# A change to a kernel

A Trainium2 kernel in Tile. Each change is traced through the code before it is run; then its result is given, and at the end why.

## The inputs

From the reference program:

~~~python
D_MODEL = 2048
BATCH = 1
SEQ = 256
DEPTH = 2
D_MIX = D_MODEL
GROUP_W = D_MIX // 4
LRU_W = GROUP_W
LRU_BLOCKS = 8
LRU_BLOCK_W = LRU_W // LRU_BLOCKS
LRU_CONV = 4
LRU_C = 8.0
ATT_HEADS = 8
ATT_KV_HEADS = 2
ATT_GROUP = ATT_HEADS // ATT_KV_HEADS
ATT_HEAD_DIM = GROUP_W // ATT_HEADS
ROPE_AXIS = ATT_HEAD_DIM // 2
ROPE_THETA = 10000.0
Q_BLOCK = 128
GRID_W = 64
HY_W = GROUP_W
HY_CONV = 3
HY_ORDER = 2
HY_BANDS = 8
HY_EMB = 2 * HY_BANDS + 1
HY_FFN = 64
HY_TARGET = 1e-2
HY_FAST_DECAY = 0.3
HY_SLOW_DECAY = 1.5
ML_HEADS = 4
ML_HEAD_DIM = GROUP_W // ML_HEADS
ML_CHUNK = 128
D_FF = -(-8 * D_MODEL // 768) * 256
EPS = 1e-6
IN_SIZES = (LRU_W, LRU_W, ATT_HEADS * ATT_HEAD_DIM, ATT_KV_HEADS * ATT_HEAD_DIM, ATT_KV_HEADS * ATT_HEAD_DIM, 3 * HY_W, GROUP_W, GROUP_W, GROUP_W, GROUP_W, 4 * ML_HEADS)
D_IN = sum(IN_SIZES)
kernel_name = 'hybrid_parallel_group_encoder'
~~~

The reference program's inputs, by name, type and shape:

~~~text
x: float32 [1, 256, 2048]
c: float32 [1, 2048]
w_in: float32 [2, 2048, 5392]
b_in: float32 [2, 5392]
w_out: float32 [2, 2048, 2048]
norm_mix_g: float32 [2, 2048]
norm_ffn_g: float32 [2, 2048]
ada_w: float32 [2, 2048, 12288]
ada_b: float32 [2, 12288]
lru_conv_w: float32 [2, 4, 512]
lru_conv_b: float32 [2, 512]
lru_wa: float32 [2, 2, 8, 64, 64]
lru_ba: float32 [2, 2, 512]
lru_wx: float32 [2, 2, 8, 64, 64]
lru_bx: float32 [2, 2, 512]
lru_lambda: float32 [2, 2, 512]
att_q_norm_g: float32 [2, 64]
att_k_norm_g: float32 [2, 64]
hy_conv_w: float32 [2, 3, 1536]
hy_conv_b: float32 [2, 1536]
hy_w1: float32 [2, 17, 64]
hy_b1: float32 [2, 64]
hy_w2: float32 [2, 64, 64]
hy_b2: float32 [2, 64]
hy_w3: float32 [2, 64, 2048]
hy_sin_freq: float32 [2, 64]
hy_decay: float32 [2, 2048]
hy_skip: float32 [2, 2, 512]
ml_norm_g: float32 [2, 512]
ffn_w1: float32 [2, 2048, 5632]
ffn_w3: float32 [2, 2048, 5632]
ffn_w2: float32 [2, 5632, 2048]
final_g: float32 [2048]
~~~

## The kernel

This version passes the check below. Parts that the changes do not touch are left out, as marked.

~~~python
import math
from contextlib import ExitStack
import numpy as np
import concourse.bacc as bacc
import concourse.bass as bass
import concourse.tile as tile
from concourse import mybir
from concourse.bass_utils import run_bass_kernel_spmd
F32 = mybir.dt.float32
F32R = mybir.dt.float32r
AF = mybir.ActivationFunctionType
ALU = mybir.AluOpType
AX = mybir.AxisListType
PSUM = bass.MemoryType.PSUM
P = 128
DEPTH = 2
D = 2048
T = 256
KT = D // P
DFF = 5632
FB = DFF // P
EPS = 1e-6
PARTS = ((0, 15), (15, 30), (30, 44))
BIG = 1e30
_W = dict(b_in=43, nmix=16, nffn=16, ada_b=96, lcw=16, lcb=4, lba=8, lbx=8, lam=8, qg=1, kg=1,
          hcw=36, hcb=12, skip=8, mlg=4, hb1=1, hb2=1, hsf=1, fin=16)
COL = {}
# ... lines 28 to 31 left out
NPAR = _o
_A_X, _A_G, _B_Q, _B_K, _B_V, _C_U, _D_Q, _D_K, _D_V, _D_O, _GATES = (
    0, 512, 1024, 1536, 1664, 1792, 3328, 3840, 4352, 4864, 5376)
def _in_columns():
    c = np.arange(P)
    blocks = []
    for half in range(2):
        for part in range(3):
            for i in range(2):
                blocks.append(_C_U + part * 512 + (half * 2 + i) * P + c)
    for base in (_D_Q, _D_K, _D_V):
        blocks += [base + i * P + c for i in range(4)]
# ... lines 44 to 50 left out
IN_BLOCKS = _in_columns()
GATE_ROWS = np.concatenate([np.arange(4), 32 + np.arange(4), 64 + np.arange(4), 96 + np.arange(4)])
GATE_COLS = np.concatenate([_GATES + np.arange(4), _GATES + 8 + np.arange(4),
                            _GATES + 4 + np.arange(4), _GATES + 12 + np.arange(4)])
def _out_rows():
    r = [1024 + np.arange(1024)]
    for i in range(4):
        r += [512 + 64 * i + np.arange(64), 512 + 64 * (i + 4) + np.arange(64)]
    return np.concatenate(r + [np.arange(512)])
OUT_ROWS = _out_rows()
def _constants():
# ... lines 62 to 84 left out
    col = np.tile(np.arange(64, dtype=f), T // 64)
    rope = np.zeros((P, 512), f)
    perm = np.zeros((P, P), f)
    for p in range(P):
        d = p % 64
        ang = (row if d < 32 else col) * inv[d % 16]
        rope[p, :T] = np.cos(ang)
        rope[p, T:] = np.sin(ang)
        if d % 32 < 16:
            perm[p + 16, p] = -1.0
        else:
            perm[p - 16, p] = 1.0
    c["rope"] = rope
    spread = np.zeros((P, 7, P), f)
    for i in range(5):
        spread[2 * i, i, :64] = 1.0
        spread[2 * i + 1, i, 64:] = 1.0
    c["perm"] = np.concatenate([perm, spread.reshape(P, -1)], axis=1)
    n = np.arange(T)
    fr = np.arange(T)
# ... lines 105 to 133 left out
def _layout(i):
# ... lines 135 to 149 left out
    def cols(v):
        return v.reshape(-1, P).T
    par = np.zeros((P, DEPTH, NPAR), np.float32)
    for l in range(DEPTH):
        def put(name, v):
            par[:v.shape[0], l, COL[name]:COL[name] + v.shape[1]] = v
# ... lines 156 to 163 left out
        put("lcb", cols(a["lru_conv_b"][l]))
        put("lba", cols(a["lru_ba"][l]))
        put("lbx", cols(a["lru_bx"][l]))
        put("lam", cols(a["lru_lambda"][l]))
        put("qg", np.tile(a["att_q_norm_g"][l], 2)[:, None])
        put("kg", np.tile(a["att_k_norm_g"][l], 2)[:, None])
        put("hcw", cols(a["hy_conv_w"][l]))
        put("hcb", cols(a["hy_conv_b"][l]))
        put("skip", cols(a["hy_skip"][l]))
        put("mlg", cols(a["ml_norm_g"][l]))
        put("hb1", a["hy_b1"][l][:, None])
        put("hb2", a["hy_b2"][l][:, None])
        put("hsf", a["hy_sin_freq"][l][:, None])
        put("fin", cols(a["final_g"]))
    o["par"] = par
    lg = np.zeros((DEPTH, P, 2, 2, 4, P), np.float32)
    for k, name in enumerate(("lru_wa", "lru_wx")):
        w = a[name]
        for b in range(8):
            h = 64 * (b % 2)
            lg[:, h:h + 64, k, :, b // 2, h:h + 64] = w[:, :, b].transpose(0, 2, 1, 3)
    o["lru_w"] = lg.reshape(DEPTH, P, 16 * P)
    hw = np.zeros((64, DEPTH, P), np.float32)
    hw[:17, :, :64] = a["hy_w1"].transpose(1, 0, 2)
    hw[:, :, 64:] = a["hy_w2"].transpose(1, 0, 2)
    o["hy_w"] = hw
    w3 = np.zeros((DEPTH, 4, 68, 512), np.float32)
    w3[:, :, :64] = a["hy_w3"].reshape(DEPTH, 64, 4, 512).transpose(0, 2, 1, 3)
    w3[:, 0, 64:] = a["hy_decay"].reshape(DEPTH, 4, 512)
    o["hy_w3"] = w3
    for k, v in _constants().items():
        o["k_" + k] = v
    return {k: np.ascontiguousarray(v) for k, v in o.items()}
IN_LEAD, OUT_LEAD, FFN_LEAD = 4, 5, 3
RATES = ((96 / 29, 32 / 14, 96 / 53), (64 / 29, 32 / 14, 0.0))
class Lazy:
    def __init__(self, n, make):
        self.n, self.make, self.made = n, make, []
    def __len__(self):
        return self.n
    def __getitem__(self, k):
        while len(self.made) <= k:
            self.made.append(self.make(len(self.made)))
        return self.made[k]
class Net:
    NRAW, NHL, NADA = 5, 3, 2
    BUFS = dict(h=16, y=16, p=4, s=11, e=5)
    TAGS = dict(h="h", w3="y", pl="s",
                dft="y", spec="y", sl="y", yc="y", yd="y", yb="y", ya="y", g="y", lr="y", li="y",
                he="s", hz="s", vt="s", hn="s", mask="s", gs="s", bs="s", ve="s", ht="s", hd="s",
                rope="s", perm="s", avt="s", aq="s", lw="s", xc="s", lh="s", lb="s",
                hsq="e", hs="e", ta="e", tb="e", me="e", pe="e", pt="e", lt="e")
    def __init__(self, ctx, tc, d):
        self.tc, self.nc, self.d = tc, tc.nc, d
        self.n = 0
        self.last = None
        e = ctx.enter_context
        self.cp = e(tc.tile_pool(name="cp", bufs=1))
        self.wp = e(tc.tile_pool(name="wp", bufs=self.NHL))
        self.sp = e(tc.tile_pool(name="sp", bufs=1))
        self.tp = e(tc.tile_pool(name="tp", bufs=5))
        self.yp = e(tc.tile_pool(name="yp", bufs=12))
        self.pa = e(tc.tile_pool(name="pa", bufs=3, space=PSUM))
        self.pm = e(tc.tile_pool(name="pm", bufs=5, space=PSUM))
        nc = self.nc
        self.par = self.cp.tile([P, DEPTH, NPAR], F32, name="par")
        nc.sync.dma_start(self.par, d["par"])
        self.ident = self.cp.tile([P, P], F32, name="ident")
        nc.sync.dma_start(self.ident, d["k_ident"])
        self.misc = self.cp.tile([P, 16], F32, name="misc")
        nc.sync.dma_start(self.misc, d["k_misc"])
        self.one = self.misc[:, 0:1]
    def nm(self, s):
        self.n += 1
        return f"{s}_{self.n}"
    def slot(self, s, dt=F32):
        tag = self.TAGS[s]
        return self.sp.tile([P, 512], dt, tag=tag, name=self.nm(s), bufs=self.BUFS[tag])
    def pair(self, s):
        return self.sp.tile([P, 1024], F32, tag="p", name=self.nm(s), bufs=self.BUFS["p"])
    def tmp(self, s, tag="tmp"):
        return self.tp.tile([P, T], F32, tag=tag, name=self.nm(s))
    def mtmp(self, s):
        return self.tmp(s, "mtmp")
    def tiny(self, n, s="v"):
        t = self.yp.tile([P, 20], F32, tag="tiny", name=self.nm(s))
        return t[:, :n]
    def bank(self, s="m"):
        return self.pm.tile([P, 512], F32, tag="m", name=self.nm(s))
    def pc(self, l, name, i=0, n=1):
        c = COL[name] + i
        return self.par[:, l, c:c + n]
    def load(self, dst, src):
        if self.last is None:
            self.nc.sync.dma_start(dst, src)
        else:
            with self.tc.issue_after(self.last):
                self.nc.sync.dma_start(dst, src)
    def weights(self, items):
        self.items = items
        self.n_dma = self.n_split = self.n_use = 0
        self.raw, self.hl = {}, {}
    def _load(self):
        ap, n = self.items[self.n_dma]
        t = self.wp.tile([P, 1024], F32, tag="raw", name=self.nm("raw"), bufs=self.NRAW)
        self.last = self.nc.sync.dma_start(t[:, :n], ap).ins
        self.raw[self.n_dma] = t
        self.n_dma += 1
    def _split(self):
        k = self.n_split
        n = self.items[k][1]
        t = self.raw.pop(k)
        with self.tc.high_priority(offset=1500):
            hi = self.wp.tile([P, 1024], F32R, tag="hi", name=self.nm("hi"))
            lo = self.wp.tile([P, 1024], F32R, tag="lo", name=self.nm("lo"))
            self.nc.scalar.activation(hi[:, :n], t[:, :n], AF.Copy)
            self.nc.vector.tensor_tensor(lo[:, :n], t[:, :n], hi[:, :n].bitcast(F32), ALU.subtract)
        self.hl[k] = (hi, lo)
        self.n_split += 1
    def fetch(self):
        k = self.n_use
        while self.n_dma < min(len(self.items), k + self.NRAW):
            self._load()
        while self.n_split < min(len(self.items), k + self.NHL):
            self._split()
    def next_weights(self):
        k = self.n_use
        self.fetch()
        self.n_use += 1
        return self.hl.pop(k)
    def abank(self):
        return self.pa.tile([P, 512], F32, tag="a", name=self.nm("a"))
    def product(self, banks, acts, m):
        mm = self.nc.tensor.matmul
        nk = len(acts)
        per = 8 // m
        for done in range(0, nk, per):
            use = [acts[done + i] for i in range(min(per, nk - done))]
            for ps in banks:
                hi, lo = self.next_weights()
                for i, a in enumerate(use):
                    for b in range(m):
                        o = ps[:, b * T:(b + 1) * T]
                        c = slice((i * m + b) * P, (i * m + b + 1) * P)
                        first = done + i == 0
                        last = done + i == nk - 1
                        mm(o, hi[:, c], a[:, :T], start=first and b == 0, stop=False, skip_group_check=True)
                        mm(o, hi[:, c], a[:, T:], start=False, stop=False, skip_group_check=True)
                        mm(o, lo[:, c], a[:, :T], start=False, stop=last, skip_group_check=True)
    def products(self, n, lead, acts):
        banks = [self.abank() if i < 3 else self.bank("a") for i in range(lead)]
        self.product(banks, acts, 2)
        yield from banks
        for _ in range(n - lead):
            ps = self.abank()
            self.product([ps], acts, 2)
            yield ps
    def split(self, dst, src):
        self.nc.scalar.activation(dst[:, :T], src, AF.Copy)
        self.nc.vector.tensor_tensor(dst[:, T:], src, dst[:, :T].bitcast(F32), ALU.subtract)
    def ada_init(self, order):
        nc = self.nc
        self.cb = self.cp.tile([P, D], F32, name="cb")
# ... lines 327 to 330 left out
        for i in range(4):
            nc.tensor.matmul(ps[i], self.misc[0:1, 0:1].to_broadcast([1, P]), row[:, i * 512:(i + 1) * 512], start=True, stop=True)
        for i in range(4):
            nc.scalar.activation(self.cb[:, i * 512:(i + 1) * 512], ps[i], AF.Copy)
        self.mod = [self.cp.tile([P, 96], F32, name=f"mod{l}") for l in range(DEPTH)]
        self.acc = [self.cp.tile([P, 96, 2], F32, name=f"acc{l}") for l in range(DEPTH)]
# ... lines 337 to 339 left out
    def ada(self, n, wide=False):
        nc = self.nc
        self.ada_left += n
        while self.ada_left >= 0.999 and self.ada_at < len(self.ada_items):
# ... lines 344 to 348 left out
            else:
                t = self.wp.tile([P, 1024], F32, tag="ada", name=self.nm("ada"), bufs=self.NADA)
# ... lines 351 to 355 left out
            if b // 16 not in (2, 5):
                nc.vector.scalar_tensor_tensor(self.mod[l][:, b:b + 1], self.acc[l][:, b, 0:1], self.acc[l][:, b, 1:2],
                                               self.pc(l, "ada_b", b), ALU.add, ALU.add)
            elif b % 16 == 15:
                m = self.mod[l][:, b - 15:b + 1]
                nc.vector.tensor_tensor(m, self.acc[l][:, b - 15:b + 1, 0], self.acc[l][:, b - 15:b + 1, 1], ALU.add)
                nc.vector.tensor_tensor(m, m, self.pc(l, "ada_b", b - 15, 16), ALU.add)
    def modc(self, l, j, k):
        b = j * 16 + k
        while self.ada_at <= self.ada_items.index((l, b | 15 if j in (2, 5) else b, 1)):
            self.ada(1, wide=l == 0 and j < 2)
        return self.mod[l][:, b:b + 1]
    def rsqrt(self, v, n):
        nc = self.nc
        r, a = self.tiny(n, "r"), self.tiny(n, "a")
        nc.scalar.activation(a, v, AF.Sqrt)
        nc.vector.reciprocal(r, a)
        b, c = self.tiny(n, "b"), self.tiny(n, "c")
        nc.vector.tensor_tensor(b, r, r, ALU.mult)
        nc.vector.scalar_tensor_tensor(b, b, -0.5, v, ALU.mult, ALU.mult)
        nc.vector.scalar_tensor_tensor(c, b, 1.5, r, ALU.add, ALU.mult)
        return c
    def square(self, k):
        nc = self.nc
        if k == 0:
            self.sq = self.cp.tile([P, T], F32, tag="sq", name=self.nm("sq"))
# ... lines 382 to 386 left out
        if k < KT - 2:
            nc.gpsimd.tensor_tensor(self.sq, self.sq, t, ALU.add)
        else:
            self.sqs.append(t)
    def rstd(self):
        nc = self.nc
        ps = self.bank("ss")
        for n, sq in enumerate(self.sqs):
            for tt in range(2):
                nc.tensor.matmul(ps[:, tt:tt + 1], sq[:, tt * P:(tt + 1) * P], self.one, start=n + tt == 0, stop=n == 2,
                                 skip_group_check=True)
        v, r = self.tiny(2), self.tiny(2)
        nc.vector.tensor_scalar(v, ps[:, :2], 1.0 / D, EPS, ALU.mult, ALU.add)
        nc.gpsimd.tensor_tensor(r, v, self.misc[:, 6:8], ALU.pow)
        pb = self.bank("rb")
        for tt in range(2):
            nc.tensor.transpose(pb[:, tt * P:(tt + 1) * P], r[:, tt:tt + 1].to_broadcast([P, P]), self.ident)
        return pb[:, :T]
    def norm(self, l, gname, jsh, jsc):
        nc = self.nc
        rb = self.rstd()
        def make(k):
            sc, sh = self.modc(l, jsc, k), self.modc(l, jsh, k)
            with self.tc.high_priority(offset=50):
                g = self.yp.tile([P, 1], F32, tag="g", name=self.nm("g"))
                nc.vector.scalar_tensor_tensor(g, sc, 1.0, self.pc(l, gname, k), ALU.add, ALU.mult)
                t = self.tmp("h")
                nc.vector.scalar_tensor_tensor(t, self.x[k], g, rb, ALU.mult, ALU.mult)
                h = self.slot("h", F32R)
                nc.scalar.activation(h[:, :T], t, AF.Identity, bias=sh)
                nc.vector.scalar_tensor_tensor(h[:, T:], t, sh, h[:, :T].bitcast(F32), ALU.add, ALU.subtract)
            return h
        return Lazy(KT, make)
    def dft(self):
        k = []
        for i in range(5):
            t = self.slot("dft")
            self.load(t, self.d["k_dft"][:, i])
            k.append(t)
        return k
    def sine(self, ps, b, sf):
        nc = self.nc
        z, n = self.mtmp("z"), self.mtmp("n")
        hi = float(np.float32(2 * math.pi))
# ... lines 431 to 438 left out
        nc.vector.tensor_scalar(z[q], z[q], 3.1415925, -3.1415925, ALU.min, ALU.max)
        h = self.mtmp("sin")
        nc.scalar.activation(h[q], z[q], AF.Sin)
        return h
    def filters(self):
        nc, d = self.nc, self.d
        ft = self.mtmp("feat")
        nc.sync.dma_start(ft[:17, :], d["k_feat"])
        w = self.cp.tile([64, DEPTH, P], F32, name="hw")
        nc.sync.dma_start(w, d["hy_w"])
        h = [ft[:17, :]] * DEPTH
        for c, n, b in ((0, 17, "hb1"), (64, 64, "hb2")):
            for l in range(DEPTH):
                ps = self.bank()
                nc.tensor.matmul(ps[:64, :T], w[:n, l, c:c + 64], h[l], start=True, stop=True)
                h[l] = self.sine(ps[:64, :T], self.pc(l, b), self.pc(l, "hsf"))[:64, :]
        return h
    def spectra(self, h):
# ... lines 457 to 459 left out
        self.kept = nc.dram_tensor("spectra", (DEPTH, 2, 2, 3, P, 512), F32, kind="Internal").ap()
# ... lines 461 to 468 left out
    def third(self, l):
        w3 = [self.slot("w3") for _ in range(4)]
        for q in range(4):
            self.nc.sync.dma_start(w3[q][:68, :], self.d["hy_w3"][l, q])
        dc = w3[0][64:68, :]
        self.nc.scalar.activation(dc, dc, AF.Abs)
        return w3
    def early(self, n):
        self.ada(min(n, 64 - self.ada_at), wide=True)
        k = min(self.ada_at // 4, KT)
        if k:
            self.h0[k - 1]
        if k >= 6 and not self.n_dma:
            self.fetch()
    def spectrum(self, l, o, dft, h2, w3):
        nc = self.nc
        hs = {}
        sq = self.slot("hsq")
        for dr in range(2):
            q = o * 2 + dr
            dec = self.bank()
            nc.tensor.matmul(dec, self.ident[64:68, 64 + q:65 + q].to_broadcast([4, P]), w3[0][64:68, :], start=True, stop=True)
            yield
            for tt in range(2):
                ps = self.bank()
                nc.tensor.matmul(ps, h2[:, tt * P:(tt + 1) * P], w3[q][:64, :], start=True, stop=True)
                e = self.slot("he")
                nc.scalar.activation(e, dec, AF.Exp, scale=self.misc[:, 4 + tt:5 + tt])
                nc.vector.tensor_tensor(e, ps, e, ALU.mult)
                hs[dr, tt] = e
                if dr == 0 and tt == 0:
                    nc.scalar.activation(sq, e, AF.Square)
                else:
                    s = self.slot("hs")
                    nc.scalar.activation(s, e, AF.Square)
                    nc.gpsimd.tensor_tensor(sq, sq, s, ALU.add)
                yield
        pl, mi = {}, {}
        for tt in range(2):
            f, b = hs[0, tt], hs[1, tt]
            m, mn = self.misc[:, 3 - 3 * tt:4 - 3 * tt], self.misc[:, 8 + tt:9 + tt]
            pl[tt], mi[tt] = self.slot("pl"), b
            nc.vector.scalar_tensor_tensor(pl[tt], b, m, f, ALU.mult, ALU.add)
            nc.vector.scalar_tensor_tensor(b, b, mn, f, ALU.mult, ALU.add)
            yield
        def tf(cols, src, tiles):
            ps = self.bank()
            for tt in range(2):
                nc.tensor.matmul(ps, cols(tt), src[tt], start=tt == 0, stop=tt == 1)
            for k, c in tiles:
                for hf in range(2):
                    if (k, hf) not in sl:
                        sl[k, hf] = self.slot("sl")
                    nc.scalar.activation(sl[k, hf][:, c * T:(c + 1) * T], ps[:, hf * T:(hf + 1) * T], AF.Copy)
        sl = {}
        tf(lambda tt: dft[tt][:, 0:P], pl, [(0, 0)])
# ... lines 525 to 535 left out
        for ci in range(4):
            nc.tensor.matmul(ps[:, ci:ci + 1], sq[:, ci * P:(ci + 1) * P], self.one, start=True, stop=True)
        v = self.tiny(4)
        nc.vector.tensor_scalar(v, ps[:, :4], EPS, None, ALU.add)
        self.rs[l][o] = self.rsqrt(v, 4)
        yield
    def spectra_of(self, l, hf):
        s = []
        for o in range(2):
            s.append([self.slot("spec") for _ in range(3)])
            for k in range(3):
                self.load(s[o][k], self.kept[l, hf, o, k])
        return s
    def taps(self, src, dst, w, b, left):
        nc = self.nc
        nc.scalar.activation(dst, src, AF.Identity, bias=b, scale=w[left])
        for j, wj in enumerate(w):
            s = left - j
            if s > 0:
                nc.vector.scalar_tensor_tensor(dst[:, s:], src[:, :T - s], wj, dst[:, s:], ALU.mult, ALU.add)
            elif s < 0:
                nc.vector.scalar_tensor_tensor(dst[:, :s], src[:, -s:], wj, dst[:, :s], ALU.mult, ALU.add)
    def hyena(self, l, hf, pv, dft, spec, rs):
        nc = self.nc
        z = []
        for part in range(3):
            dst = self.slot("hz")
            for ci in range(2):
                ch = part * 4 + hf * 2 + ci
                self.taps(pv[part][:, ci * T:(ci + 1) * T], dst[:, ci * T:(ci + 1) * T],
                          [self.pc(l, "hcw", j * 12 + ch) for j in range(3)], self.pc(l, "hcb", ch), 1)
            z.append(dst)
        cur = z[0]
        for o in range(2):
            pt = self.bank()
            for tt in range(2):
                for ci in range(2):
                    nc.tensor.transpose(pt[:, tt * T + ci * P:tt * T + (ci + 1) * P],
                                        cur[:, ci * T + tt * P:ci * T + (tt + 1) * P], self.ident)
            vt = self.slot("vt")
            nc.scalar.activation(vt, pt, AF.Copy)
            ys = []
            for i in range(2):
                pu = self.bank()
                for c, base in ((0, 0), (1, 2)):
                    for tt in range(2):
                        nc.tensor.matmul(pu[:, c * T:(c + 1) * T], dft[tt][:, (base + i) * P:(base + i + 1) * P],
                                         vt[:, tt * T:(tt + 1) * T], start=tt == 0, stop=tt == 1)
                ta, tb = self.slot("ta"), self.slot("tb")
                s0 = spec[o][0 if i == 0 else 2]
                nc.vector.tensor_tensor(ta, pu, s0, ALU.mult)
                if i == 0:
                    nc.vector.tensor_tensor(tb, pu, spec[o][1], ALU.mult)
                else:
                    v3 = lambda t: t.rearrange("p (a b) -> p a b", a=2)
                    nc.vector.tensor_tensor(v3(tb), v3(pu), v3(s0)[:, ::-1, :], ALU.mult)
                nc.gpsimd.tensor_tensor(ta[:, :T], ta[:, :T], ta[:, T:], ALU.subtract)
                nc.gpsimd.tensor_tensor(tb[:, :T], tb[:, :T], tb[:, T:], ALU.add)
                ys.append((ta, tb))
            py = self.bank()
            nxt = self.slot("hn")
            for ci in range(2):
                o_ = py[:, ci * T:(ci + 1) * T]
                for i in range(2):
                    for c in range(2):
                        nc.tensor.matmul(o_, ys[i][c][:, ci * P:(ci + 1) * P],
                                         dft[3 + i][:, c * T:(c + 1) * T], start=(i, c) == (0, 0), stop=(i, c) == (1, 1))
                n_ = nxt[:, ci * T:(ci + 1) * T]
                nc.scalar.activation(n_, cur[:, ci * T:(ci + 1) * T], AF.Copy, scale=self.pc(l, "skip", o * 4 + hf * 2 + ci))
                k = hf * 2 + ci
                nc.vector.scalar_tensor_tensor(n_, o_, rs[o][:, k:k + 1], n_, ALU.mult, ALU.add)
            nc.vector.tensor_tensor(nxt, nxt, z[1 + o], ALU.mult)
            cur = nxt
        out = []
        for ci in range(2):
            y = self.slot("yc", F32R)
            self.split(y, cur[:, ci * T:(ci + 1) * T])
            out.append(y)
        return out
    def attention(self, l, pq, pkv):
        nc = self.nc
        rope, perm = self.slot("rope"), [self.slot("perm"), self.slot("perm")]
        self.load(rope, self.d["k_rope"])
        for i in range(2):
            self.load(perm[i], self.d["k_perm"][:, i * 512:(i + 1) * 512])
        src = [pq[0][:, :T], pq[0][:, T:], pq[1][:, :T], pq[1][:, T:], pkv[:, :T]]
        pt = self.bank()
        for tt in range(2):
            nc.tensor.transpose(pt[:, tt * P:(tt + 1) * P], pkv[:, T + tt * P:T + (tt + 1) * P], self.ident)
        vt = self.slot("avt")
        nc.scalar.activation(vt[:, :T], pt[:, :T], AF.Copy)
        ps = self.bank()
        for i in range(5):
            sq = self.mtmp("asq")
            nc.scalar.activation(sq, src[i], AF.Square)
            for tt in range(2):
                c = tt * 10 + i * 2
                nc.tensor.matmul(ps[:, c:c + 2], sq[:, tt * P:(tt + 1) * P], self.misc[:, 1:3], start=True, stop=True)
        v = self.tiny(20)
        nc.vector.tensor_scalar(v, ps[:, :20], 1.0 / 64, EPS, ALU.mult, ALU.add)
        r = self.rsqrt(v, 20)
        ps = self.bank()
        for tt in range(2):
            nc.tensor.transpose(ps[:10, tt * P:(tt + 1) * P], r[:, tt * 10:tt * 10 + 10], self.ident)
        rt = self.mtmp("rt")
        nc.scalar.activation(rt[:10, :], ps[:10, :T], AF.Copy)
        rot = []
        for i in (4, 0, 1, 2, 3):
            pb = self.bank()
            nc.tensor.matmul(pb[:, :T], perm[(i + 1) // 4][:10, (i + 1) % 4 * P:((i + 1) % 4 + 1) * P], rt[:10, :],
                             start=True, stop=True)
            q, a = self.slot("aq"), self.mtmp("aa")
            nc.vector.scalar_tensor_tensor(q[:, :T], src[i], self.pc(l, "kg" if i == 4 else "qg"), pb[:, :T],
                                           ALU.mult, ALU.mult)
            pr = self.bank()
            nc.tensor.matmul(pr[:, :T], perm[0][:, :P], q[:, :T], start=True, stop=True)
            nc.vector.tensor_tensor(a, pr[:, :T], rope[:, T:], ALU.mult)
            nc.gpsimd.tensor_tensor(q[:, T:], q[:, :T], rope[:, :T], ALU.mult)
            nc.vector.tensor_tensor(q[:, :T], q[:, T:], a, ALU.add)
            rot.append(q)
        k, qs = rot[0], rot[1:]
        out = []
        for i in range(4):
            half = [slice(hh * 64, hh * 64 + 64) for hh in range(2)]
            sc, pe, pT = [], [], []
            for hh in range(2):
                sc.append(self.bank())
                for qt in range(2):
                    nc.tensor.matmul(sc[hh][:, qt * T:(qt + 1) * T], qs[i][half[hh], qt * P:(qt + 1) * P],
                                     k[half[hh], :T], start=True, stop=True)
            for hh in range(2):
                mx, sm = self.tiny(2), self.tiny(2)
                nc.vector.tensor_reduce(mx, sc[hh].rearrange("p (a b) -> p a b", a=2), AX.X, ALU.max)
                nc.vector.tensor_scalar(mx, mx, -0.125, None, ALU.mult)
                pe.append(self.slot("pe"))
                for qt in range(2):
                    c = slice(qt * T, (qt + 1) * T)
                    nc.scalar.activation(pe[hh][:, c], sc[hh][:, c], AF.Exp, bias=mx[:, qt:qt + 1], scale=0.125,
                                         accum_out=sm[:, qt:qt + 1])
                nc.vector.reciprocal(sm, sm)
                for qt in range(2):
                    c = slice(qt * T, (qt + 1) * T)
                    nc.vector.tensor_scalar(pe[hh][:, c], pe[hh][:, c], sm[:, qt:qt + 1], None, ALU.mult)
            for hh in range(2):
                pb = self.bank()
                for kt in range(2):
                    for qt in range(2):
                        nc.tensor.transpose(pb[:, kt * T + qt * P:kt * T + (qt + 1) * P],
                                            pe[hh][:, qt * T + kt * P:qt * T + (kt + 1) * P], self.ident)
                pT.append(self.slot("pt"))
                nc.scalar.activation(pT[hh], pb, AF.Copy)
            po = self.bank()
            for hh in range(2):
                for kt in range(2):
                    nc.tensor.matmul(po[half[hh], :T], vt[:, kt * P + hh * 64:kt * P + hh * 64 + 64],
                                     pT[hh][:, kt * T:(kt + 1) * T], start=kt == 0, stop=kt == 1)
            y = self.slot("yb", F32R)
            self.split(y, po[:, :T])
            out.append(y)
        return out
    def mlstm(self, l, pq, pk, pv, gates):
        nc = self.nc
        mask = self.slot("mask")
        self.load(mask, self.d["k_mask"])
        a, lf = self.mtmp("ga"), self.mtmp("lf")
        nc.scalar.activation(a, gates, AF.Abs)
        nc.scalar.activation(a, a, AF.Exp, scale=-1.0)
        nc.scalar.activation(a, a, AF.Ln, bias=1.0)
        nc.vector.scalar_tensor_tensor(lf, gates, 0.0, a, ALU.min, ALU.subtract)
        ps = self.bank()
        nc.tensor.matmul(ps[:64, :T], self.ident[64:, 64:], lf[64:, :], start=True, stop=True)
        gs, bs = self.slot("gs"), self.slot("bs")
        h64 = slice(0, 64)
        nc.scalar.activation(bs[h64, T:], ps[:64, :T], AF.Copy)
        b, c, g, m = bs[:, :T], gs[:, :T], gs[:, T:], bs[:, T:]
        f, r = slice(0, 32), slice(32, 64)
        one = self.mtmp("one")
        nc.gpsimd.memset(one, 1.0)
        nc.vector.tensor_tensor_scan(b[f], one[f], m[f], 0.0, ALU.mult, ALU.add)
        nc.vector.tensor_tensor_scan(b[r, ::-1], one[r], m[r, ::-1], 0.0, ALU.mult, ALU.add)
# ... lines 716 to 722 left out
        for tt in range(2):
            for j, s in enumerate((c, m)):
                o = (tt * 2 + j) * 64
                nc.tensor.transpose(ps[:, o:o + 64], s[h64, tt * P:(tt + 1) * P], self.ident[h64, h64])
        ce = self.mtmp("ce")
        nc.scalar.activation(ce, ps[:, :T], AF.Copy)
        ve = {}
        for tt in range(2):
            for hp in range(2):
                pt = self.bank()
                for j in range(2):
                    o = j * T + tt * P
                    nc.tensor.transpose(pt[:, j * P:(j + 1) * P], pv[hp][:, o:o + P], self.ident)
                v = self.slot("ve")
                v3 = v[:, :258].rearrange("p (a b) -> p a b", a=2)
                nc.scalar.activation(v3[:, :, :P], pt[:, :T].rearrange("p (a b) -> p a b", a=2), AF.Copy)
                nc.gpsimd.memset(v3[:, :, P:], 1.0)
                ve[tt, hp] = v
        ht = {}
        ss = self.tiny(8)
        for hp in range(2):
            pp = {}
            for j in range(2):
# ... lines 746 to 748 left out
                for s in range(2):
                    nc.tensor.matmul(st[:, s * T:(s + 1) * T], pk[hp][:, j * T + s * P:j * T + (s + 1) * P],
                                     pq[hp][:, cols], start=True, stop=True)
                for dr in range(2):
                    row = h + 32 * dr
                    gb = self.bank()
                    nc.tensor.matmul(gb[:, :T], self.ident[h64, row:row + 1].to_broadcast([64, P]), g[h64],
                                     start=True, stop=True)
                    e = self.slot("me")
                    w = ((slice(0, 256), slice(0, 256), 0, slice(0, 256)),
                         (slice(256, 384), slice(128, 256), 1, slice(0, 128))) if dr == 0 else (
                        (slice(0, 128), slice(0, 128), 0, slice(384, 512)),
                        (slice(128, 384), slice(0, 256), 1, slice(256, 512)))
# ... lines 762 to 769 left out
            for tt in range(2):
                den, rd = self.tiny(4), self.tiny(4)
                pn = [self.bank(), self.bank()]
                for dr in range(2):
                    for j in range(2):
                        if dr == 0:
                            src = [(0, 0)] if tt == 0 else [(0, 128), (1, 256)]
                        else:
                            src = [(0, 0), (1, 128)] if tt == 0 else [(1, 256)]
                        for n, (s, o) in enumerate(src):
                            nc.tensor.matmul(pn[dr][:, j * 129:j * 129 + 129], pp[j, dr][:, o:o + P],
                                             ve[s, hp][:, j * 129:j * 129 + 129], start=n == 0, stop=n == len(src) - 1)
                    cm = tt * P + 64 + 32 * dr + hp * 2
                    dn = pn[dr][:, :258].rearrange("p (a b) -> p a b", a=2)[:, :, P]
# ... lines 784 to 791 left out
                for j in range(2):
                    o = ht[tt, hp][:, j * P:(j + 1) * P]
                    nc.scalar.activation(o, pn[0][:, j * 129:j * 129 + P], AF.Copy, scale=rd[:, j:j + 1])
                    nc.vector.scalar_tensor_tensor(o, pn[1][:, j * 129:j * 129 + P], rd[:, 2 + j:3 + j], o,
                                                   ALU.mult, ALU.add)
                    s = self.mtmp("hsq")
                    k = tt * 4 + hp * 2 + j
                    nc.scalar.activation(s[:, :P], o, AF.Square, accum_out=ss[:, k:k + 1])
# ... lines 800 to 803 left out
        for hp in range(2):
            pb = self.bank()
            for tt in range(2):
                for j in range(2):
                    o = ht[tt, hp][:, j * P:(j + 1) * P]
                    k = tt * 4 + hp * 2 + j
                    nc.vector.tensor_scalar(o, o, r[:, k:k + 1], None, ALU.mult)
                    nc.tensor.transpose(pb[:, j * T + tt * P:j * T + (tt + 1) * P], o, self.ident)
            hn = self.slot("hd")
            for j in range(2):
                nc.scalar.activation(hn[:, j * T:(j + 1) * T], pb[:, j * T:(j + 1) * T], AF.Copy,
                                     scale=self.pc(l, "mlg", hp * 2 + j))
            out.append(hn)
        return out
    def softplus(self):
        nc = self.nc
        lam = self.cp.tile([P, DEPTH, 8], F32, name="lam")
        x, z, z2, s = (self.cp.tile([P, DEPTH, 8], F32, name=n) for n in ("sx", "sz", "sz2", "ss"))
        for l in range(DEPTH):
            nc.vector.tensor_copy(lam[:, l], self.pc(l, "lam", 0, 8))
        nc.scalar.activation(x, lam, AF.Abs)
        nc.scalar.activation(x, x, AF.Exp, scale=-1.0)
# ... lines 826 to 836 left out
        self.sp4 = self.cp.tile([P, DEPTH, 8], F32, name="sp4")
        self.sp8 = self.cp.tile([P, DEPTH, 8], F32, name="sp8")
        nc.vector.tensor_scalar(self.sp4, s, 4.0, None, ALU.mult)
        nc.vector.tensor_scalar(self.sp8, s, -8.0, None, ALU.mult)
    def rglru(self, l, px):
        nc = self.nc
        wg = [self.slot("lw") for _ in range(4)]
        for i in range(4):
            self.load(wg[i], self.d["lru_w"][l, :, i * 512:(i + 1) * 512])
        xc = []
        for i in range(2):
            t = self.slot("xc")
            for j in range(2):
                k = i * 2 + j
                self.taps(px[i][:, j * T:(j + 1) * T], t[:, j * T:(j + 1) * T],
                          [self.pc(l, "lcw", q * 4 + k) for q in range(4)], self.pc(l, "lcb", k), 2)
            xc.append(t)
        it = [(dr, i, j) for dr in range(2) for i in range(2) for j in range(2)]
        r, gi, th = ({(dr, i): self.slot(n) for dr in range(2) for i in range(2)} for n in ("lr", "li", "lt"))
        def cut(j):
            return slice(j * T, (j + 1) * T)
        for dr in range(2):
            for i in range(2):
                for g, t, bn in ((0, r, "lba"), (1, gi, "lbx")):
                    ps = self.bank()
                    for j in range(2):
                        k = i * 2 + j
                        nc.tensor.matmul(ps[:, cut(j)], wg[g * 2 + dr][:, k * P:(k + 1) * P], xc[i][:, cut(j)],
                                         start=True, stop=True)
                        nc.scalar.activation(t[dr, i][:, cut(j)], ps[:, cut(j)], AF.Sigmoid,
                                             bias=self.pc(l, bn, dr * 4 + k))
        for dr, i, j in it:
            k = dr * 4 + i * 2 + j
            nc.scalar.activation(th[dr, i][:, cut(j)], r[dr, i][:, cut(j)], AF.Tanh, scale=self.sp4[:, l, k:k + 1])
        for dr, i, j in it:
            k = dr * 4 + i * 2 + j
            nc.scalar.activation(r[dr, i][:, cut(j)], r[dr, i][:, cut(j)], AF.Exp, scale=self.sp8[:, l, k:k + 1])
        hs = [None, None]
        for dr in range(2):
            for i in range(2):
                a, s, u = r[dr, i], th[dr, i], gi[dr, i]
                nc.scalar.activation(s, s, AF.Sqrt)
                nc.vector.scalar_tensor_tensor(u, a, 1.0, u, ALU.add, ALU.mult)
                nc.gpsimd.tensor_tensor(s, s, xc[i], ALU.mult)
                nc.vector.tensor_tensor(u, u, s, ALU.mult)
                e = 0 if dr == 0 else T - 1
                nc.vector.memset(a.rearrange("p (a b) -> p a b", a=2)[:, :, e:e + 1], 0.0)
                if dr == 0:
                    hs[i] = self.slot("lh")
                    nc.vector.tensor_tensor_scan(hs[i], a, u, 0.0, ALU.mult, ALU.add)
                else:
                    hb = self.slot("lb")
                    nc.vector.tensor_tensor_scan(hb[:, ::-1], a[:, ::-1], u[:, ::-1], 0.0, ALU.mult, ALU.add)
                    nc.vector.tensor_tensor(hs[i], hs[i], hb, ALU.add)
        return hs
    def gated(self, h, g, s):
        out = []
        for i in range(2):
            self.nc.vector.tensor_tensor(h[i], h[i], g[i], ALU.mult)
            for j in range(2):
                y = self.slot(s, F32R)
                self.split(y, h[i][:, j * T:(j + 1) * T])
                out.append(y)
        return out
    def proj(self, l, h, blk, n, func=AF.Identity, scale=False):
        nc = self.nc
        out = []
        for i in range(n):
            ps = next(self.banks)
            if i % 2 == 0:
                t = self.pair("p")
            o = t[:, i % 2 * 512:i % 2 * 512 + 512]
            for b in range(2):
                c = slice(b * T, (b + 1) * T)
                k = blk + i * 2 + b
                if scale:
                    nc.scalar.activation(o[:, c], ps[:, c], func, bias=self.bqs[:, l, k - 12:k - 11], scale=P ** -0.5)
                else:
                    nc.scalar.activation(o[:, c], ps[:, c], func, bias=self.pc(l, "b_in", k))
            self.ada(self.rate)
            out.append(o)
        return out
    def mixer(self, l, h):
        nc = self.nc
        yc = []
        self.banks = self.products(21, IN_LEAD, h)
        dft = None
        for hf in range(2):
            pv = self.proj(l, h, hf * 6, 3)
            dft = dft or self.dft()
            spec = self.spectra_of(l, hf)
            yc += self.hyena(l, hf, pv, dft, spec, self.rs[l])
        dq = self.proj(l, h, 12, 2, scale=True)
        dk = self.proj(l, h, 16, 2)
        dv = self.proj(l, h, 20, 2)
        ps = self.abank()
        self.product([ps], h, 1)
        gates = self.mtmp("gates")
        nc.scalar.activation(gates, ps[:, :T], AF.Identity, bias=self.pc(l, "b_in", 42))
        hd = self.mlstm(l, dq, dk, dv, gates)
        pq = self.proj(l, h, 24, 2)
# ... lines 938 to 946 left out
    def add_to_stream(self, l, acts, jg, squares, lead):
        for j, ps in enumerate(self.products(8, lead, acts)):
            for b in range(2):
                k = j * 2 + b
                g = self.modc(l, jg, k)
                self.nc.vector.scalar_tensor_tensor(self.x[k], ps[:, b * T:(b + 1) * T], g, self.x[k], ALU.mult, ALU.add)
                if squares:
                    self.square(k)
            self.ada(self.rate)
    def ffn(self, l, h):
        nc = self.nc
        for p, (k0, k1) in enumerate(PARTS):
            self.rate = RATES[l][1 if p == 0 else 2]
            gs = []
            for ps in self.products(k1 - k0, 1 if p else FFN_LEAD, h):
                s = self.tmp("s")
                nc.scalar.activation(s, ps[:, :T], AF.Silu)
# ... lines 964 to 970 left out
    def weight_items(self):
        d, it = self.d, []
        def put(aps, k0, k1, w=256):
            per = 1024 // w
            for k in range(k0, k1, per):
                n = min(per, k1 - k)
                it.extend((ap[:, k:k + n, :].rearrange("p a b -> p (a b)"), n * w) for ap in aps)
        def pairs(aps, lead, k0=0, k1=KT):
            put(aps[:lead], k0, k1)
            for ap in aps[lead:]:
                put([ap], k0, k1)
        for l in range(DEPTH):
# ... lines 983 to 986 left out
            pairs([d["w_out"][l, j] for j in range(8)], OUT_LEAD)
            for p, (k0, k1) in enumerate(PARTS):
                pairs([d["w13"][l, j] for j in range(k0, k1)], 1 if p else FFN_LEAD)
                pairs([d["w2"][l, j] for j in range(8)], 1, k0, k1)
        return it
    def run(self, out):
# ... lines 993 to 996 left out
        xs = self.cp.tile([P, KT, T], F32, name="x")
# ... lines 998 to 1002 left out
        self.weights(self.weight_items())
        self.ada(4, wide=True)
        self.h0 = h = self.norm(0, "nmix", 0, 1)
        self.early(4)
        self.spectra(h2)
        self.bqs = self.cp.tile([P, DEPTH, 4], F32, name="bqs")
        nc.vector.tensor_scalar(self.bqs, self.par[:, :, COL["b_in"] + 12:COL["b_in"] + 16], P ** -0.5, None, ALU.mult)
        self.softplus()
        for l in range(DEPTH):
            h = h or self.norm(l, "nmix", 0, 1)
            self.rate = RATES[l][0]
            y = self.mixer(l, h)
            self.add_to_stream(l, y, 2, True, OUT_LEAD)
            h = self.norm(l, "nffn", 3, 4)
            self.ffn(l, h)
            h = None
        rb = self.rstd()
        for q in range(4):
            t = self.wp.tile([P, 4, T], F32, tag="raw", name=self.nm("o"), bufs=self.NRAW)
            for i in range(4):
                k = q * 4 + i
                nc.vector.scalar_tensor_tensor(t[:, i], self.x[k], self.pc(0, "fin", k), rb, ALU.mult, ALU.mult)
            nc.sync.dma_start(out[:, q * 4:q * 4 + 4], t)
def kernel(**inputs):
    arrays = _layout(inputs)
    nc = bacc.Bacc("TRN2", target_bir_lowering=False, num_devices=1)
    d = {k: nc.dram_tensor("in_" + k, v.shape, F32, kind="ExternalInput").ap() for k, v in arrays.items()}
    out = nc.dram_tensor("out_0", (P, KT, T), F32, kind="ExternalOutput").ap()
    with tile.TileContext(nc, schedule_with_timeline_sim=True) as tc, ExitStack() as ctx:
        Net(ctx, tc, d).run(out)
    r = run_bass_kernel_spmd(nc, [{"in_" + k: v for k, v in arrays.items()}], core_ids=[0])
    return np.ascontiguousarray(r.results[0]["out_0"].transpose(2, 1, 0)).reshape(1, T, D)
~~~

## The check

Each version is built for the chip and then run in the instruction-level simulator with its race detector on. The run must end, and the outputs must be finite and agree with the reference within bounds. A version can fail by a data race, a semaphore race, a deadlock, NaN or inf, wrong values, a read of memory that it has not written, or a refusal by the build. The simulator fills memory that was never written with NaN and refuses most reads of bytes that still belong to an earlier tile. Tile gives a tile its slot at its first write; tiles of one tag take their slots in the order in which the code first writes them, while other ready work may be reordered; a deadlock over slots is found when the kernel is built.

## Change 1, to the kernel above

~~~diff
--- before.py
+++ after.py
@@ -206,12 +206,12 @@
             self.made.append(self.make(len(self.made)))
         return self.made[k]
 class Net:
-    NRAW, NHL, NADA = 5, 3, 2
-    BUFS = dict(h=16, y=16, p=4, s=11, e=5)
+    NRAW, NHL, NADA = 3, 3, 2
+    BUFS = dict(h=16, y=16, p=4, s=11, e=8)
     TAGS = dict(h="h", w3="y", pl="s",
                 dft="y", spec="y", sl="y", yc="y", yd="y", yb="y", ya="y", g="y", lr="y", li="y",
                 he="s", hz="s", vt="s", hn="s", mask="s", gs="s", bs="s", ve="s", ht="s", hd="s",
-                rope="s", perm="s", avt="s", aq="s", lw="s", xc="s", lh="s", lb="s",
+                rope="y", perm="y", aq="y", lw="s", xc="s",
                 hsq="e", hs="e", ta="e", tb="e", me="e", pe="e", pt="e", lt="e")
     def __init__(self, ctx, tc, d):
         self.tc, self.nc, self.d = tc, tc.nc, d
@@ -622,8 +622,9 @@
         pt = self.bank()
         for tt in range(2):
             nc.tensor.transpose(pt[:, tt * P:(tt + 1) * P], pkv[:, T + tt * P:T + (tt + 1) * P], self.ident)
-        vt = self.slot("avt")
-        nc.scalar.activation(vt[:, :T], pt[:, :T], AF.Copy)
+        box = [self.slot("aq") for _ in range(3)]
+        vt = box[0][:, T:]
+        nc.scalar.activation(vt, pt[:, :T], AF.Copy)
         ps = self.bank()
         for i in range(5):
             sq = self.mtmp("asq")
@@ -640,18 +641,17 @@
         rt = self.mtmp("rt")
         nc.scalar.activation(rt[:10, :], ps[:10, :T], AF.Copy)
         rot = []
-        for i in (4, 0, 1, 2, 3):
+        for n, i in enumerate((4, 0, 1, 2, 3)):
             pb = self.bank()
             nc.tensor.matmul(pb[:, :T], perm[(i + 1) // 4][:10, (i + 1) % 4 * P:((i + 1) % 4 + 1) * P], rt[:10, :],
                              start=True, stop=True)
-            q, a = self.slot("aq"), self.mtmp("aa")
-            nc.vector.scalar_tensor_tensor(q[:, :T], src[i], self.pc(l, "kg" if i == 4 else "qg"), pb[:, :T],
-                                           ALU.mult, ALU.mult)
+            q, a = box[(n + 1) // 2][:, (n + 1) % 2 * T:((n + 1) % 2 + 1) * T] if n else box[0][:, :T], self.mtmp("aa")
+            nc.vector.scalar_tensor_tensor(q, src[i], self.pc(l, "kg" if i == 4 else "qg"), pb[:, :T], ALU.mult, ALU.mult)
             pr = self.bank()
-            nc.tensor.matmul(pr[:, :T], perm[0][:, :P], q[:, :T], start=True, stop=True)
+            nc.tensor.matmul(pr[:, :T], perm[0][:, :P], q, start=True, stop=True)
             nc.vector.tensor_tensor(a, pr[:, :T], rope[:, T:], ALU.mult)
-            nc.gpsimd.tensor_tensor(q[:, T:], q[:, :T], rope[:, :T], ALU.mult)
-            nc.vector.tensor_tensor(q[:, :T], q[:, T:], a, ALU.add)
+            nc.gpsimd.tensor_tensor(q, q, rope[:, :T], ALU.mult)
+            nc.vector.tensor_tensor(q, q, a, ALU.add)
             rot.append(q)
         k, qs = rot[0], rot[1:]
         out = []
@@ -662,7 +662,7 @@
                 sc.append(self.bank())
                 for qt in range(2):
                     nc.tensor.matmul(sc[hh][:, qt * T:(qt + 1) * T], qs[i][half[hh], qt * P:(qt + 1) * P],
-                                     k[half[hh], :T], start=True, stop=True)
+                                     k[half[hh], :], start=True, stop=True)
             for hh in range(2):
                 mx, sm = self.tiny(2), self.tiny(2)
                 nc.vector.tensor_reduce(mx, sc[hh].rearrange("p (a b) -> p a b", a=2), AX.X, ALU.max)
@@ -882,12 +882,11 @@
                 e = 0 if dr == 0 else T - 1
                 nc.vector.memset(a.rearrange("p (a b) -> p a b", a=2)[:, :, e:e + 1], 0.0)
                 if dr == 0:
-                    hs[i] = self.slot("lh")
-                    nc.vector.tensor_tensor_scan(hs[i], a, u, 0.0, ALU.mult, ALU.add)
+                    hs[i] = a
+                    nc.vector.tensor_tensor_scan(a, a, u, 0.0, ALU.mult, ALU.add)
                 else:
-                    hb = self.slot("lb")
-                    nc.vector.tensor_tensor_scan(hb[:, ::-1], a[:, ::-1], u[:, ::-1], 0.0, ALU.mult, ALU.add)
-                    nc.vector.tensor_tensor(hs[i], hs[i], hb, ALU.add)
+                    nc.vector.tensor_tensor_scan(a[:, ::-1], a[:, ::-1], u[:, ::-1], 0.0, ALU.mult, ALU.add)
+                    nc.vector.tensor_tensor(hs[i], hs[i], a, ALU.add)
         return hs
     def gated(self, h, g, s):
         out = []
~~~

### Trace

1. The diff, hunk by hunk.
 - `NRAW` goes 5→3 and `e` 5→8. `rope`, `perm`, `aq` move from tag `s` to `y` (16 slots). `avt`, `lh`, `lb` leave `TAGS`.
 - Attention: `box`, three `aq` tiles, holds `vt` in the upper half of `box[0]`.
 - Rope loop: q tiles become half tiles of `box`, and the rotation is done in place.
 - Score matmul: `k[half[hh], :]`.
 - `rglru`: both scans write over `a`; `hs[i] = a` keeps `r[0, i]`, a `y` tile, as the result.

2. Names and space. The printed callers of `avt`, `lh` and `lb` are all removed, so no printed line raises a KeyError. `raw` loses 2 × 4 KiB and `e` gains 3 × 2 KiB: 2 KiB less per partition, so no new space risk.

3. Does `NRAW = 3` starve `_split`? At k = 0, `_load` makes items 0..2 and `_split` takes 0..2. At k = 1, item 3 is loaded into the slot freed by split 0, then split. `n_split` never passes `n_dma`, since both bounds are k + 3. The output loop writes 4·256 = 1024 columns into `raw`, each tile released after its DMA. Nothing blocks here.

4. Box indices. n = 0: `box[0][:, :T]` (k). n = 1: `box[1]`, half 0. n = 2: 3 // 2 = 1, half 1. n = 3: `box[2]`, half 0. n = 4: 5 // 2 = 2, half 1. `vt` is `box[0][:, T:]`. All six pieces are disjoint, each [128, 256]. First writes fall in order box 0, 1, 2. `vt[:, kt * P + hh * 64 : ...]` ends at 256 at most, so the read is inside the written half.

5. In-place rotation. The vector write fills q; the matmul into `pr` reads the unrotated q; `nc.gpsimd.tensor_tensor(q, q, rope[:, :T], ALU.mult)` overwrites it. Could the matmul see the product? Tile records the read before the write and orders the two engines. The final add needs `a`, which came from `pr`. GpSimd operands are all in SBUF, which suits the Trainium skill's statement that this engine cannot access PSUM. The values equal q·cos + rot(q)·sin as before.

6. Score matmul: `qs[i][half[hh], qt * P : ...]` and `k[half[hh], :]` share start partition 0 or 64, with shapes [64, 128] and [64, 256]. Legal and same values.

7. In-place scans. `tensor_tensor_scan(a, a, u, ...)` has output and first input at identical addresses and directions, reversed views included, so each element is read for the step that writes it. The memset precedes them. For dr = 1, `hs[i]` is `r[0, i]` and `a` is `r[1, i]`, distinct tiles. Values hold.

8. Now the `y` slots. Tiles live through the output product: yc 4, yd 4, yb 4, ya 4, exactly 16, because `add_to_stream` runs later products over all acts. `rglru` itself needs lr 4 + li 4 = 8. For the old code to fit, at most eight other `y` tiles are live at `rglru`: yc and one more group. The order of calls after `pq` in `mixer` is left out, so the orders that fit must be weighed.

9. What does tag `s` say of that order? Old attention uses rope 1, perm 2, avt 1, aq 5, and `perm[1]` is last read before the fifth `aq` tile is written, so it needs 8 of 11 at once. That leaves three: either `hd` (2, still ungated) or the two `lh` tiles, not both. So either attention precedes `rglru` with `hd` waiting, or `yd` was gated, `rglru` ran, and attention followed with `lh` waiting. An order that gates ya before attention is possible too.

10. First order, attention early. In attention: yc 4 + rope 1 + perm 2 + box 3 = 10, then yb 4 = 14. Fits. `rglru`: yc 4 + yb 4 + 8 = 16. Fits. Afterwards li and `r[1, *]` go, but `r[0, 0]` and `r[0, 1]` stay: 10 live.

11. Second order, attention after `rglru`: yc 4 + yd 4 + r 2 + rope 1 + perm 2 + box 3 = 16, just full. After the rotation rope and perm go: 13; yb0..yb2 make 16; `box[1]` is released after i = 1's scores, so yb3 has a slot. Fits, and then yc 4 + yd 4 + yb 4 + r 2 = 14.

12. Does `gated` for ya fit when it comes last? In both orders, with yd and yb already made, 12 finished tiles plus `r[0, 0]` and `r[0, 1]` make 14. i = 0: ya0 and ya1 bring it to 16. `r[0, 0]` is then read for the last time and freed: 15. i = 1: `y = self.slot(s, F32R)`; ya2 takes it to 16. ya3's first write is `activation(dst[:, :T], src, AF.Copy)` with src = `h[1][:, T:]`, which is `r[0, 1]`. That tile is released only after this split has read it, and the split needs a slot first. The other 15 slots hold yc, yd, yb, ya0..ya2, all waiting for the output product, which needs ya3. This is a cycle.

13. Is there an order that escapes? If ya is gated before yd in the first order: 10 live, ya brings at most 14, both `r[0, *]` go, 12, then yd makes 16. That fits, with `hd` in `s`. If instead ya is gated before attention with yd already made, 12 finished tiles plus rope, perm and box need 18, with none of those six freed before `box[2]` is first written; that sticks too. `OUT_ROWS` lists the mixture's C, D, B, then A rows, so A's tiles are consumed last, which favours gating ya last, though it does not prove it.

14. Before the change, `lh` lay in `s`, so the last gate needed 12 + 4 = 16 `y` slots with nothing else held. The reuse of `a` is what adds the seventeenth tile.

15. Weighing. Arithmetic, operands, indices and space close. The remaining fault is the slot cycle at ya3, which the build would find; it follows if A's gate comes after yd and yb, and is avoided only if yd is gated last. Those `mixer` lines are left out, so doubt remains. The forecast is a deadlock over the `y` slots.

Verdict before the run: it deadlocks (chance of passing: 35 in 100).

### Result

The version deadlocked.

~~~text
DeadlockException: Deadlock detected!
Tile ya_931_4855 (needed by I-4856, InstActivation from kernel.py::322) is waiting for a slot of tag 'y' of pool 'sp' (bufs=16); all of that tag's slots are held by lr_838_4198, ya_928_4845, ya_929_4848, ya_930_4852, yb_754_3752, yb_768_3800, yb_782_3848, yb_796_3896, yc_402_1664, yc_403_1667, yc_471_2071, yc_472_2074, yd_924_4831, yd_925_4834, yd_926_4838, yd_927_4841.
Tile hi_986_5345 (needed by I-5347, InstActivation from kernel.py::279) is waiting for a slot of tag 'hi' of pool 'wp' (bufs=3); all of that tag's slots are held by hi_977_5255, hi_980_5285, hi_983_5315.
Tile raw_994_5433 (needed by I-5434, InstDMACopy from kernel.py::269) is waiting for a slot of tag 'raw' of pool 'wp' (bufs=3); all of that tag's slots are held by raw_985_5343, raw_988_5373, raw_991_5403.
If the tiles on a line above must be live at the same time, raise bufs= for their tag or give some of them another tag.
  line 1030, in kernel: with tile.TileContext(nc, schedule_with_timeline_sim=True) as tc, ExitStack() as ctx:
~~~

## Trying a fix

Step 12 found this: `ya_931` is ya3, and the 16 `y` holders are `lr_838`, three `ya`, four `yb`, four `yc` and four `yd`. The result `hs[1]` needs storage outside `y`; `xc[i]`, already read for the last time, supplies it without another slot.

~~~diff
--- before.py
+++ after.py
@@ -887,5 +887,6 @@
                 else:
                     nc.vector.tensor_tensor_scan(a[:, ::-1], a[:, ::-1], u[:, ::-1], 0.0, ALU.mult, ALU.add)
-                    nc.vector.tensor_tensor(hs[i], hs[i], a, ALU.add)
+                    nc.vector.tensor_tensor(xc[i], hs[i], a, ALU.add)
+                    hs[i] = xc[i]
         return hs
     def gated(self, h, g, s):
~~~

After the backward add no `lr` tile is read again, so the last gate needs 12 + 4 = 16 `y` slots. The `xc` tiles stay in `s` longer; with two waiting `hd` tiles that is 4 of 11. The write into `xc[i]` comes after GpSimd's last read of it, which Tile orders. Space is unchanged. What remains is a fault that the deadlock hid, such as the in-place scans or the left-out lines, and that risk looks modest. Chance of passing: 88 in 100.

The patched version passed the check.

The run confirms that the deadlock is gone and that the outputs pass with both in-place scans kept; it was not run on a chip. The patch cures the fault. It keeps the whole change, but the two `xc` tiles now hold their `s` slots until the gate, where before they were free after `rglru`. Raising `y` to 17 would be another place to mend: it takes the 2 KiB that step 2 counts as saved.

## Why change 1 failed

The rule comes from the check's text: a tile takes its slot at its first write, so a split that reads a tile of its output's own tag needs one slot more than the finished outputs. The deadlock message shows that the slot comes back only when its holder is released. Before the change the gated result lay in `lh`, under tag `s`, so the last gate asked `y` for nothing but its outputs.

On a chip. The build stops while the instructions are being ordered, so no program exists and nothing reaches a chip.

The trace in hindsight. Step 12 decided it, down to ya3's first activation and the one remaining r tile; steps 8 and 14 supply the 16 and the seventeenth. Steps 8 to 13 rested on the call order in left-out `mixer` lines, argued from slot counts and `OUT_ROWS`. The message settles that doubt: its tile numbers put yb before the lr tile and yd before ya, so attention ran before `rglru` and A's gate came last. The escape in step 13, ya before yd, was not taken. The patched version keeps the `NRAW = 3` of step 3, the box layout and in-place rotation of steps 4 and 5, and the in-place scans of step 7, so all of these hold together in the simulator.

To carry over. When a change returns an existing tile in place of a fresh one, check which tag that tile sits in and recount that tag at each first write up to the last read of the result, with every tile held for the consumer that follows.
